# A change to a kernel

A Trainium2 kernel in raw Bass. Each change is traced through the code before it is run; then its result is given, and at the end why.

## The inputs

From the reference program:

~~~python
D_MODEL = 1024
BATCH = 1
SEQ = 256
DEPTH = 2
HEAD_DIM = 64
MOBA_HEADS = 8
MOBA_BLOCK = 256
MOBA_TOPK = 3
SB_HEADS = 8
MLA_HEADS = 8
MLA_Q_LORA = 256
MLA_KV_LORA = 128
MLA_NOPE = 64
MLA_ROPE = 32
MLA_V = 64
MLA_QK = MLA_NOPE + MLA_ROPE
ROPE_THETA = 500000.0
PARTIAL_ROT = HEAD_DIM // 4
Q_BLOCK = 128
D_FF = 2816
N_BRANCH = 3
BRANCH_W = 512
N_SUB = 3
EPS = 1e-6
MOBA_W = MOBA_HEADS * HEAD_DIM
SB_W = SB_HEADS * HEAD_DIM
SPLIT_1 = 3 * MOBA_W
SPLIT_2 = SPLIT_1 + 3 * SB_W
SPLIT_3 = SPLIT_2 + MLA_Q_LORA
SPLIT_4 = SPLIT_3 + MLA_KV_LORA
SPLIT_5 = SPLIT_4 + MLA_ROPE
N_IN = SPLIT_5 + N_BRANCH * D_MODEL
CHUNK = 64
N_MIXERS = 2
N_LAYERS_A = (DEPTH + 1) // 2
N_LAYERS_B = DEPTH // 2
A_HEADS = 8
A_HEAD_DIM = 64
A_V_DIM = 2 * A_HEAD_DIM
T5_BUCKETS = 32
T5_MAX_DIST = 1024
B_HEADS = 16
B_HEAD_DIM = D_MODEL // B_HEADS
LEFT_CHUNKS = 8
BAND = (LEFT_CHUNKS + 1) * CHUNK
MAX_REL = 256
N_EXPERTS = 16
N_GROUPS = 4
E_PER_GROUP = N_EXPERTS // N_GROUPS
TOPK_GROUPS = 1
def setup_inputs(seed=0):
    out = dict(first_inputs(seed))
    for name, value in second_inputs(seed + 1).items():
        if name != "x":
            out[name + "_2"] = value
    return out
def setup_inputs(seed=0):
    import zlib
    import numpy as np
    out = dict(_drawn_inputs(seed))
    spreads = {}
    factors = {'mla_q_norm': 3.23,
     'ada_b_2': 4.241,
     'norm_mix_g_2': 8.0,
     'norm_ffn_g_2': 3.979,
     't5_bias_2': 3.646,
     'a_q_gain_2': 8.0,
     'a_k_gain_2': 8.0,
     'a_lambda_2': 3.836,
     'a_subln_g_2': 8.0,
     'b_q_gain_2': 8.0,
     'b_k_gain_2': 8.0,
     'b_rel_bias_2': 8.0}
    for name, (base, spread) in spreads.items():
        noise = np.random.default_rng([zlib.crc32(name.encode()), seed]).standard_normal(out[name].shape)
        drawn = base * np.exp(spread * noise) if base else spread * noise
        out[name] = __import__('jax').numpy.asarray(drawn.astype(out[name].dtype))
    for name, factor in factors.items():
        out[name] = (out[name] * factor).astype(out[name].dtype)
    return out
~~~

## The kernel

This version passes the check below. Parts that the changes do not touch are left out, as marked.

~~~python
from contextlib import ExitStack
import math
import numpy as np
import concourse.bass as bass
from concourse import mybir
F32 = mybir.dt.float32
F32R = mybir.dt.float32r
ACT = mybir.ActivationFunctionType
ALU = mybir.AluOpType
AX = mybir.AxisListType.X
P = 128
S = 256
NT = S // P
D = 1024
KT = D // P
DEPTH = 2
FF = 2816
HD = 64
# ... lines 19 to 24 left out
EXP, EF = 16, 512
GROUPS = 4
# ... lines 27 to 29 left out
BLK = 256
CW = 2048
SLOTS = 64
# ... lines 33 to 43 stand in the diff
MOE_BLOCKS = EXP * EF // BLK
PROJ_W = 6 * 512 + QL + KVL + ROPE
MQ, MK = 1536, 2304
# ... lines 47 to 70 left out
    at = {}
    def use(*what):
        at[what] = len(at)
# ... lines 74 to 90 left out
        self.turns = {s: [] for s in range(slots)}
# ... lines 92 to 105 left out
        return dict(n=16, u=len(self.tr_at) + 2, th=4, tf=2 + (4 if y else 0), req=4 + y, src=4 + y, sq=4 + y, po=3, hu=9, fo=3,
                    sc=16, mx=16, pr=16, ov=self.slots)
# ... lines 108 to 117 left out
for _name, _w in (("ident", P), ("ones", P), ("tri", P), ("before", P), ("slots", P), ("twin", SLOTS), ("causal", 384), ("strict", 384),
                  ("cos_p", NT * 8), ("sin_p", NT * 8), ("cos_m", NT * 16), ("sin_m", NT * 16),
                  ("rank", NT * EXP), ("grank", NT * GROUPS)):
    CONST[_name] = (_at, _at + _w)
    _at += _w
# ... lines 123 to 129 stand in the diff
N_VEC = _at
def make_plan():
    steps = []
    for l in range(DEPTH):
        steps += [("norm", 3 * l), ("ffn", 3 * l, FFN_BLOCKS, None), ("resid", 3 * l)]
# ... lines 135 to 142 left out
    at = dict.fromkeys(kinds, 0)
    plan = []
    for step in steps:
        plan.append((step, dict(at)))
        kind = step[0]
        uses = {
            "norm": dict(u=4, th=4, tf=4, req=NT, src=1),
            "mixer": dict(n=MIX_CHUNKS, u=len(MIX_TR), th=8, tf=2, req=1, src=1, sc=24, mx=16, pr=24, ov=24, st=8, mg=4,
                          po=6, hu=MIX_HALVES, fo=len(MIX_BLOCKS)),
            "out": dict(n=4, u=2, tf=2),
            "route": dict(u=3, th=1), "heads": (DIFF if step[1] == "a" else BAND).counts() if kind == "heads" else {},
            "backT": dict(u=4, th=4),
# ... lines 155 to 161 stand in the diff
            used = dict(req=NT if step[1] < 6 else 0)
        else:
            used = uses[kind]
        for name, c in used.items():
# ... lines 166 to 193 left out
MOE_TR = moe_events()
MOE_TURNS = 2 + len(MOE_TR)
def moe_up_at(n0, e, j):
# ... lines 197 to 210 stand in the diff
    unit_base = {k: FIRST_UNITS + FFN_UNITS * i for i, (k, _) in enumerate(dense_steps)}
    assert FIRST_UNITS + FFN_UNITS * len(dense_steps) == UNITS and FFN_BLOCKS == FFN_UNITS + 2
    assert block_order(FFN_BLOCKS)[0] == 2
    with ExitStack() as ctx:
        def sb(name, shape, dt=F32):
            return ctx.enter_context(nc.sbuf_tensor(name, shape, dt))
        def sem(name):
            return ctx.enter_context(nc.semaphore(name))
# ... lines 219 to 230 left out
        proj = sb("proj", [P, NT, PROJ_W])
# ... lines 232 to 240 left out
        qk = sb("qk", [P, 16, S])
# ... lines 242 to 244 left out
        hid_hi = yT_hi[:, 0:2, :].rearrange("p a s -> p (a s)")
        hid_lo = yT_lo[:, 0:2, :].rearrange("p a s -> p (a s)")
        tf_at = nc.sbuf_base
        tf = sb("tf", [P, 2, 512])
        prob = sb("prob", [P, 2, 384])
        soft_p = sb("soft_p", [P, 2, 384])
        mv = sb("mv", [P, NT, 512])
        z_mix = sb("z_mix", [P, NT, D])
        probT = pair[:].rearrange("p a t c -> p a (t c)")[:, :, 0:384]
# ... lines 254 to 267 stand in the diff
        nmax = sb("nmax", [P, 2, 2])
        rsum = sb("rsum", [P, 2, 2])
        rinv = sb("rinv", [P, 2, 2])
        lam = sb("lam", [P, 4 * HD])
        lam_s = sb("lam_s", [P, 4])
        rw = sb("rw", [P, KT * EXP])
        rw_hi = sb("rw_hi", [P, KT * EXP], F32R)
# ... lines 275 to 282 left out
        acc = ctx.enter_context(nc.psum_tensor("acc", [P, 4, 512], F32))
        gu = ctx.enter_context(nc.psum_tensor("gu", [P, 2, 512], F32))
        tr = ctx.enter_context(nc.psum_tensor("tr", [P, 2, 512], F32))
        h_banks = [acc[:, j, :] for j in range(4)] + [gu[:, j, :] for j in range(2)]
        landed = [sem(f"landed{i}") for i in range(STAGES)]
# ... lines 288 to 290 left out
        tr_full = sem("tr_full")
        tr_free = sem("tr_free")
# ... lines 293 to 320 left out
        bias_ld = [sem("bias_ld0"), sem("bias_ld1")]
        vec_ld = sem("vec_ld")
        ld = sem("ld")
# ... lines 324 to 335 stand in the diff
        count_ready = sem("count_ready")
        pick_ready = sem("pick_ready")
        both_ready = sem("both_ready")
        rwhi_ready = sem("rwhi_ready")
        rw_ready = sem("rw_ready")
        lam_dot = sem("lam_dot")
        lam_exp = sem("lam_exp")
        mh_ready = sem("mh_ready")
        st_out = sem("st_out")
        N_LD = 5
# ... lines 346 to 349 left out
        ident, ones, tri = cst("ident"), cst("ones"), cst("tri")
        block = ctx.enter_context(nc.Block())
        @block.sync
        def _(sp):
            def chunk(n, i=0, rounds=1):
                if not isinstance(i, int) or n >= STAGES:
                    sp.wait_ge(chunk_ready, n + 1 - STAGES + STAGES * rounds * i)
                at = bass.ds(n + STAGES * rounds * i, 1)
                sp.dma_start(stage[:, n % STAGES, :], wstream[at].rearrange("a p c -> (a p) c")).then_inc(
                    landed[n % STAGES], 16)
            def ada_slice(unit, q, i=0):
                m = SLICES * unit + q
                if not isinstance(i, int) or m >= SLICES:
                    sp.wait_ge(slice_sum, m + 1 - SLICES + 2 * SLICES * i)
                at = bass.ds(m + 2 * SLICES * i, 1)
                sp.dma_start(ada_stage[:, q, :], ada_stream[at].rearrange("a p c -> (a p) c")).then_inc(
                    ada_landed[q], 16)
            def stream(n, end):
                turns = (end - n) // STAGES
                if turns > 1:
                    with sp.Fori(0, turns) as i:
                        for s in range(STAGES):
                            chunk(n + s, i)
# ... lines 373 to 384 stand in the diff
                    sp.wait_ge(x_ready, NT * k)
                    for q in range(SLICES):
                        ada_slice(unit_base[k], q)
                stream(n0 + 8, n0 + 12)
                with sp.Fori(0, (FFN_UNITS - 1) // 2) as i:
# ... lines 390 to 396 left out
            sp.wait_ge(x_ready, NT * NSUB)
# ... lines 398 to 400 left out
        def _(pool):
# ... lines 402 to 426 left out
        def _(act):
            ups = 0
            def hi(n, i=0, rounds=1):
                act.wait_ge(landed[n % STAGES], 16 * (n // STAGES + 1) + 16 * rounds * i)
                act.wait_ge(pe_used, n + 1 + STAGES * rounds * i)
                act.activation(w_hi[:, n % PARTS, :], stage[:, n % STAGES, :], ACT.Copy).then_inc(hi_ready, 1)
            def ahead(n):
                if n < n_chunks:
                    hi(n)
                    hi(n + 1)
            def own(ins):
                nonlocal ups
# ... lines 439 to 456 stand in the diff
                                         accum_out=ss[:, i:i + 1])
                    if i < len(srcs) - 1:
                        own(ins)
                ins.then_inc(rs_req, 1)
            def mean_square(b, t, src, at):
                if b["req"] + t:
                    act.wait_ge(rs_req, b["req"] + t)
                act.activation(pair[:].rearrange("p a t c -> p (a t c)"), src, ACT.Square, scale=D ** -0.5,
                               accum_out=ss[:, at:at + 1]).then_inc(rs_req, 1)
            def take_hi(b, rounds, dst, plain, width=512):
                for r in range(rounds):
                    if plain:
                        act.wait_ge(tr_full, b["u"] + r + 1)
                        src = tr[:, (b["u"] + r) % 2, :]
                    else:
                        act.wait_ge(tf_ready, b["tf"] + r + 1)
                        src = tf[:, (b["tf"] + r) % 2, :]
# ... lines 474 to 483 stand in the diff
                        act.wait_ge(hid_ready, g0 + g + 2 * i)
                    act.activation(pair[:, 0], gu[:, :, 0:BLK], ACT.Silu).then_inc(sg_ready, 1)
# ... lines 486 to 492 stand in the diff
                def block_(g, i=0):
                    hi(n0 + 3 * g - 1, i)
# ... lines 495 to 501 stand in the diff
                    block_(1 + peeled, i)
# ... lines 503 to 509 stand in the diff
                def copy_both(e, j):
                    act.wait_ge(chunk_ready, moe_up_at(n0, e, j) + 2)
                    act.activation(both[:, j, :], gu[:, j, :], ACT.Copy).then_inc(both_ready, 1)
                def silu(e):
                    u = u0 + MOE_TR["turn", e]
                    act.wait_ge(tr_full, u + 1)
                    act.activation(sgT[:], tr[:, u % 2, 0:4 * SLOTS], ACT.Silu).then_inc(sg_ready, 2)
                def y_high(e, h):
# ... lines 518 to 520 left out
                    act.wait_ge(tr_full, u + 1)
                    act.activation(y_parts[h][0][:], tr[:, u % 2, :], ACT.Copy,
                                   scale=slot_w[:, q % 2, e % 4:e % 4 + 1]).then_inc(th_ready, 1)
# ... lines 524 to 532 left out
                act.nop().then_inc(hi_ready, 3 * MOE_BLOCKS)
                ahead(n0 + 3 * MOE_BLOCKS)
            def moe_dense(b):
                n0, g0, u0 = b["n"], b["hid"], b["u"] + 2
                def silu(g, i=0):
# ... lines 538 to 540 left out
                    act.activation(pair[:, 0], gu[:, :, 0:BLK], ACT.Silu).then_inc(sg_ready, 1)
                def turn_hi(g, i=0):
                    act.wait_ge(tr_full, u0 + g + 1 + 2 * i)
                    dst = yT_hi[:, 2 * (g % 2):2 * (g % 2) + 2, :].rearrange("p a s -> p (a s)")
                    act.activation(dst, tr[:, (u0 + g) % 2, :], ACT.Copy).then_inc(th_ready, 1)
# ... lines 546 to 567 left out
            def heads(b, hd):
# ... lines 569 to 572 left out
                def used(c):
# ... lines 574 to 578 left out
                def square(i):
                    if i >= 2:
                        act.wait_ge(rs_req, b["req"] + i - 1)
                    if i < 4:
                        at, scale = 1024 * (i % 2) + 512 * (i // 2), HD ** -0.5
                    else:
                        act.wait_ge(o_free, b["ov"] + 4 * (i - 3))
                        at, scale = 512 * (i - 4), 128 ** -0.5
                    act.activation(tok[:, :, 512 * (i % 2):512 * (i % 2) + 512], proj[:, :, at:at + 512], ACT.Square,
                                   scale=scale).then_inc(sq_ready, 1)
# ... lines 589 to 592 left out
                def weights(a):
                    act.wait_ge(m_ready, b["mx"] + a + 1)
                    for q, (lo, w) in enumerate(((0, 128), (128, 256))):
                        ins = act.activation(prob[:, a % 2, lo:lo + w], prob[:, a % 2, lo:lo + w], ACT.Exp,
                                             bias=nmax[:, a % 2, q:q + 1], accum_out=rsum[:, a % 2, q:q + 1])
# ... lines 598 to 659 left out
            def mixer(b, l):
# ... lines 661 to 708 left out
                def weights(s_):
                    act.wait_ge(m_ready, b["mx"] + s_ + 1)
                    for q, (lo, w) in enumerate(((0, 128), (128, 256))):
                        ins = act.activation(prob[:, s_ % 2, lo:lo + w], prob[:, s_ % 2, lo:lo + w], ACT.Exp,
                                             bias=nmax[:, s_ % 2, q:q + 1], accum_out=rsum[:, s_ % 2, q:q + 1])
# ... lines 714 to 767 left out
            for step, b in plan:
                kind = step[0]
                if kind == "norm":
                    k = step[1]
                    for t in range(NT):
                        act.wait_ge(x_ready, NT * (k - 1) + t + 1) if k else act.wait_ge(ld, 16 * N_LD)
# ... lines 774 to 780 stand in the diff
                    most = act.value_load(fullest_i[0:1, 0:1], min_val=0, max_val=S)
                    with act.If(most <= SLOTS):
                        moe(b, l)
                    with act.Else():
                        moe_dense(b)
                        act.nop().then_inc(both_ready, 2 * EXP)
# ... lines 787 to 800 left out
                elif kind == "route":
                    act.wait_ge(tr_full, b["u"] + 1)
                    act.activation(tf[0:EXP, 0, 0:S], tr[0:EXP, b["u"] % 2, 0:S], ACT.Exp, scale=-1.0).then_inc(th_ready, 1)
                    for j in range(8):
                        act.wait_ge(h_full, 8 * step[1] + j + 1)
                        part, t, half = j // 4, j // 2 % 2, j % 2
                        act.activation((h_hi, h_lo)[part][:, t, half * 512:(half + 1) * 512], h_banks[j % 6],
                                       ACT.Copy).then_inc(h_ready, 1)
        @block.vector
        def _(dve):
            ups = 0
            turn, per_turn = 0, 0
            def own(ins):
                nonlocal ups
                ups += 1
                ins.then_inc(dve_up, 1)
                dve.wait_ge(dve_up, ups + per_turn * turn)
            def lo(n, i=0, rounds=1):
                dve.wait_ge(hi_ready, n + 1 + STAGES * rounds * i)
                dve.tensor_tensor(w_lo[:, n % PARTS, :], stage[:, n % STAGES, :], w_hi[:, n % PARTS, :].bitcast(F32),
                                  ALU.subtract).then_inc(chunk_ready, 1)
            def ahead(n):
                if n < n_chunks:
                    lo(n)
                    lo(n + 1)
            def flat(ap):
                return ap.rearrange("p a b -> p (a b)")
            def take_lo(b, rounds, dst_hi, dst_lo, cols=None, width=(512, 512, 512, 512)):
                def rest(r):
                    dve.wait_ge(th_ready, b["th"] + r + 1)
# ... lines 831 to 835 left out
                for r in range(rounds):
                    if cols:
                        dve.wait_ge(tr_full, b["u"] + r + 1)
                        if r >= 2:
                            dve.wait_ge(tr_free, b["u"] + r + 1)
                        for a in range(width[r] // S):
                            c0, c1, op1 = cols(2 * r + a)
                            ins = dve.tensor_scalar(tf[:, (b["tf"] + r) % 2, a * S:(a + 1) * S],
                                                    tr[:, (b["u"] + r) % 2, a * S:(a + 1) * S], c0, c1, ALU.mult, op1)
                        ins.then_inc(tf_ready, 1)
                        if r:
                            rest(r - 1)
                    else:
# ... lines 849 to 897 stand in the diff
                dve.tensor_tensor(rw_lo[:], rw[:], rw_hi[:].bitcast(F32), ALU.subtract).then_inc(rw_ready, 1)
                lam4 = lam[:].rearrange("p (a b e) -> p a b e", a=2, b=2)
                dots = rope_t[:, 0, :].rearrange("p (a e) -> p a e", a=2)
                own(dve.tensor_tensor(dots, lam4[:, :, 0, :], lam4[:, :, 1, :], ALU.mult))
                dve.tensor_reduce(lam_s[:, 0:2], dots, AX, ALU.add).then_inc(lam_dot, 1)
# ... lines 903 to 925 stand in the diff
                else:
                    own(ins)
            def ffn(b, k, nb):
# ... lines 929 to 955 stand in the diff
                    silu(g - 1, i)
                    add(2)
                    lo(n0 + 3 * g, i)
                    add(3)
# ... lines 960 to 979 stand in the diff
                u0 = b["u"] + 2
                def select(q):
                    places = cst("slots")[:, 0:SLOTS].unsqueeze(1).to_broadcast([P, 2, SLOTS])
# ... lines 983 to 987 left out
                def take(what, dst):
                    u = u0 + MOE_TR[what]
                    dve.wait_ge(tr_full, u + 1)
                    dve.tensor_copy(dst, tr[:, u % 2, 0:dst.shape[-1]]).then_inc(tr_free, 1)
                def gathered(q, i):
                    take(("g", q, i), flat(got[q % 2][:, 2 * i:2 * i + 2, :]))
                def extra(e):
                    for what in moe_extra(e):
# ... lines 996 to 999 left out
                        elif what[0] == "pick":
                            _, q, x = what
# ... lines 1002 to 1004 left out
                def hidden(e):
                    u = u0 + MOE_TR["turn", e]
                    dve.wait_ge(sg_ready, b["hid"] + 2 * (e + 1))
                    dve.tensor_tensor(hidT[:], sgT[:], tr[:, u % 2, 4 * SLOTS:8 * SLOTS], ALU.mult).then_inc(tr_free, 1)
                def y_low(e, h):
                    u, q = u0 + MOE_TR["y", e, h], e // 4
                    dve.wait_ge(th_ready, th0 + 2 * e + h + 1)
                    dve.scalar_tensor_tensor(y_parts[h][1][:], tr[:, u % 2, :], slot_w[:, q % 2, e % 4:e % 4 + 1],
                                             y_parts[h][0][:].bitcast(F32), ALU.mult, ALU.subtract).then_inc(tr_free, 1)
# ... lines 1014 to 1126 left out
                    dve.tensor_copy(probT[:, s_ % 2, :], turned("turn", s_)[:, 0:384]).then_inc(tr_free, 1)
# ... lines 1128 to 1376 left out
            for step, b in plan:
# ... lines 1378 to 1434 left out
                elif kind == "route":
# ... lines 1436 to 1438 left out
                    pairs = rt[:, 7, :]
# ... lines 1440 to 1491 left out
        def _(pe):
# ... lines 1493 to 1500 left out
            def columns(n, dst, k0, kts, first, last, width=512, src=(hT_hi, hT_lo), i=0, pitch=512):
# ... lines 1502 to 1522 left out
            def turn(u, srcs, i=0, per=0, scaled=None):
                if scaled is None:
                    pe.wait_ge(tr_free, u + 1 + per * i)
                else:
                    pe.wait_ge(tf_ready, scaled)
                for j, src in enumerate(srcs):
                    rows_ = src.shape[-1]
                    ins = pe.transpose(tr[0:rows_, u % 2, j * P:(j + 1) * P], src, ident)
                ins.then_inc(tr_full, 1)
            def gate_row(b, u, tf0=None):
                tf0 = b["tf"] if tf0 is None else tf0
                for r in range(2):
                    pe.wait_ge(tf_ready, tf0 + r + 1)
                    pe.wait_ge(tr_free, u + r + 1)
                    pe.matmul(tr[:, (u + r) % 2, :], ones, tf[:, (tf0 + r) % 2, :], start=True,
                              stop=True).then_inc(tr_full, 1)
# ... lines 1539 to 1545 stand in the diff
                    columns(n, lambda t: gu[:, t, :], 4 * half, 4, half == 0, half == 1, i=i)
# ... lines 1547 to 1584 stand in the diff
                u0 = b["u"] + 2
                def bank(what):
                    u = u0 + MOE_TR[what]
                    pe.wait_ge(tr_free, u + 1)
                    return tr[:, u % 2, :]
                def taken(what):
                    pe.wait_ge(tr_free, u0 + MOE_TR[what] + 1 + 2)
                def gather(q, i):
# ... lines 1593 to 1599 left out
                    ins.then_inc(tr_full, 1)
                def extra(e):
                    for what in moe_extra(e):
                        if what[0] == "g":
                            gather(*what[1:])
                        elif what[0] == "pick":
# ... lines 1606 to 1609 left out
                            ins.then_inc(tr_full, 1)
                        else:
# ... lines 1612 to 1617 left out
                            ins.then_inc(tr_full, 1)
# ... lines 1619 to 1738 left out
                def u_of(*what):
                    return b["u"] + hd.tr_at[what]
# ... lines 1741 to 1852 left out
            def mixer(b, l):
                n0, f0, o0 = b["n"], b["fo"], b["ov"]
                c0 = 6 * 512
                def u_of(*what):
                    return b["u"] + MIX_TR[what]
# ... lines 1858 to 2014 left out
                copied("yT", 1, 1)
                for s_ in range(SLOT_HEADS, len(MIX_FILL)):
# ... lines 2017 to 2031 stand in the diff
                    pe.wait_ge(src_ready, b["src"] + 1)
                    for r in range(4):
                        u = b["u"] + r
                        pe.wait_ge(tf_ready, b["tf"] + r - 1) if r >= 2 else pe.wait_ge(tr_free, u + 1)
# ... lines 2036 to 2038 left out
                        ins.then_inc(tr_full, 1)
                elif kind == "ffn" and not step[3]:
                    ffn(b, step[2], step[1])
                elif kind == "ffn":
# ... lines 2043 to 2047 left out
                    with pe.Else():
                        moe_dense(b)
                        pe.wait_ge(tr_full, b["u"] + 2 + MOE_BLOCKS)
                        pe.nop().then_inc(tr_full, MOE_TURNS - MOE_BLOCKS - 2)
# ... lines 2052 to 2098 left out
def constants():
    c = np.zeros((P, N_CONST), np.float32)
    def put(name, v):
        c[:, CONST[name][0]:CONST[name][1]] = np.asarray(v, np.float32).reshape(P, -1)
    r = np.arange(P)
    put("ident", np.eye(P))
    put("ones", np.ones((P, P)))
    put("tri", (r[:, None] >= r[None, :]))
    put("before", (r[:, None] < r[None, :]))
    put("slots", np.tile(r, (P, 1)))
    put("twin", np.concatenate([np.eye(SLOTS), np.eye(SLOTS)], 0))
    keep = r[None, :] <= r[:, None]
    put("causal", np.where(np.concatenate([keep, np.ones((P, P), bool), keep], 1), 0.0, -BIG))
    keep = r[:, None] < r[None, :]
    put("strict", np.where(np.concatenate([keep, np.ones((P, P), bool), keep], 1), 0.0, -BIG))
    for name, rot in (("p", ROT), ("m", ROPE)):
        inv = np.power(np.float32(THETA), -np.arange(0, rot, 2, dtype=np.float32) / np.float32(rot)).astype(np.float32)
        ang = np.arange(S, dtype=np.float32)[:, None] * inv[None, :]
        for f, fn in (("cos", np.cos), ("sin", np.sin)):
            put(f"{f}_{name}", fn(ang).astype(np.float32).reshape(NT, P, rot // 2).transpose(1, 0, 2))
    put("rank", np.tile(np.arange(EXP, 0, -1), (P, NT)))
    put("grank", np.tile(np.arange(GROUPS, 0, -1), (P, NT)))
    return c
# ... lines 2122 to 2131 left out
def weight_stream(a):
    n_chunks = make_plan()[-1][1]["n"]
    w = np.zeros((n_chunks, P, CW), np.float32)
    at = 0
    def tiles(m, kt, width):
        return m.reshape(kt, P, width).transpose(1, 0, 2)
    def add(block, pitch=None):
        nonlocal at
        kt, width = block.shape[1], block.shape[2]
        pitch = pitch or width
        w[at].reshape(P, CW)[:, :kt * pitch].reshape(P, kt, pitch)[:, :, :width] = block
        at += 1
    def ffn(blocks):
        held = None
        for g, u, d in blocks:
            for half in range(2):
                r = slice(512 * half, 512 * half + 512)
                add(np.concatenate([tiles(g[r], 4, BLK), tiles(u[r], 4, BLK)], 2))
            if held is not None:
                add(held)
            held = tiles(d, 2, D)
        add(held)
# ... lines 2154 to 2156 left out
    def col_blocks(m, width=512):
        for half in range(2):
            add(tiles(m[512 * half:512 * half + 512], 4, width), 512)
    for l in range(DEPTH):
        dense_ffn(l, 0)
        w_in = a["mix_w_in"][l]
        def columns(c, part, width=512):
# ... lines 2164 to 2172 left out
        for what in MIX_FILL:
            if what[0] == "J":
                columns(512 * what[1], what[2])
            elif what[0] == "G":
                _, n, half, part = what
                columns(PROJ_W + n * D + half * 512, part)
            else:
                _, n, half = what
# ... lines 2181 to 2184 left out
    for l, which in enumerate("ab"):
# ... lines 2186 to 2189 left out
        for e in range(EXP + 1):
            for j in range(2):
                if e < EXP:
                    for half in range(2):
                        r, c = slice(512 * half, 512 * half + 512), slice(BLK * j, BLK * j + BLK)
                        add(np.concatenate([tiles(a["moe_w_gate_2"][l, e][r, c], 4, BLK),
                                            tiles(a["moe_w_up_2"][l, e][r, c], 4, BLK)], 2))
                if e and j == 0:
                    for half in range(2):
                        add(tiles(a["moe_w_down_2"][l, e - 1][:, 512 * half:512 * half + 512], 4, 512))
    assert at == n_chunks, (at, n_chunks)
# ... lines 2201 to 2215 stand in the diff
    put("post", a["norm_post"])
    put("q_norm", a["mla_q_norm"])
    put("kv_norm", a["mla_kv_norm"])
    for name, src in (("a_q", "a_q_gain_2"), ("a_k", "a_k_gain_2"), ("b_q", "b_q_gain_2"), ("b_k", "b_k_gain_2")):
        put(name, np.tile(a[src][0], 2))
    put("subln", a["a_subln_g_2"])
    return v
def kernel(**inputs):
    import concourse.bacc as _bacc
    from concourse.bass_utils import run_bass_kernel_spmd as _run
    a = {k: np.asarray(v) for k, v in inputs.items()}
# ... lines 2227 to 2233 stand in the diff
    }
    arrays = {k: np.ascontiguousarray(v) for k, v in arrays.items()}
    nc = _bacc.Bacc("TRN2", target_bir_lowering=False, num_devices=1, dynamic_dma_scratch_size=1024)
# ... lines 2237 to 2241 left out
~~~

## The check

Each version is built for the chip and then run in the instruction-level simulator with its race detector on. The run must end, and the outputs must be finite and agree with the reference within bounds. A version can fail by a data race, a semaphore race, a deadlock, NaN or inf, wrong values, a read of memory that it has not written, or a refusal by the build. The simulator fills memory that was never written with NaN and refuses most reads of bytes that still belong to an earlier tile.

## Change 1, to the kernel above

~~~diff
--- before.py
+++ after.py
@@ -33,11 +33,11 @@
 STAGES = 6
 PARTS = 3
 NVEC = DEPTH * 9 + DEPTH * 6
-UW = 768
-UC = UW // P
-UNITS = NVEC * D // UW
-FIRST_UNITS = 3 * D // UW
-SLICES = 4
+SLICES = 3
+UC = 2 * SLICES
+UNITS = NVEC * KT // UC
+FIRST_UNITS = 3 * KT // UC
+NORM_SLICES = KT
 FFN_UNITS = 9
 NSUB = DEPTH * 3 + DEPTH * 2
 FFN_BLOCKS = FF // BLK
@@ -123,7 +123,7 @@
 N_CONST = _at
 VEC = {}
 _at = 0
-for _name, _w in (("c", KT), ("c_2", KT), ("ada_b", NVEC * KT), ("pre", NSUB * KT), ("post", DEPTH * 3 * KT),
+for _name, _w in (("ada_b", NVEC * KT), ("pre", NSUB * KT), ("post", DEPTH * 3 * KT),
                   ("q_norm", DEPTH * 2), ("kv_norm", DEPTH), ("a_q", 1), ("a_k", 1), ("subln", 1), ("b_q", 1), ("b_k", 1)):
     VEC[_name] = (_at, _at + _w)
     _at += _w
@@ -155,7 +155,7 @@
         }
         if kind == "ffn":
             nb = step[2]
-            used = dict(n=3 * nb, u=nb + 2 + (0 if step[3] else FFN_UNITS), th=nb, tf=2, hid=nb)
+            used = dict(n=3 * nb, u=nb + 2, th=nb, tf=2, hid=nb)
             if step[3]:
                 used.update(u=MOE_TURNS)
         elif kind == "resid":
@@ -197,14 +197,12 @@
     return n0 + 2 * j if e == 0 else n0 + 6 * e - 2 + 4 * j
 def moe_down_at(n0, e, h):
     return n0 + 6 * e + (6 if e < EXP - 1 else 4) + h
-def ffn_order(start, units):
-    if not units:
-        return (lambda g: start + 2 + g), None, 2
-    return (lambda g: start + 2 + (g if g < 2 else 2 * g - 2)), (lambda g: start + 2 + 2 * g - 1), 4
+def hidden_turn(start, g):
+    return start + (g if g < 2 else g + 2)
 def block_order(nb):
     peeled = 1 if nb % 2 == 0 else 2
     return peeled, (nb - 1 - peeled) // 2
-def build(nc, wstream, ada_stream, xin, const_in, vec_in, bgate_in, lam_in, rbias_in, t5_in, rel_in, rw_in, out):
+def build(nc, wstream, ada_stream, c_in, xin, const_in, vec_in, bgate_in, lam_in, rbias_in, t5_in, rel_in, rw_in, out):
     plan = make_plan()
     n_chunks = plan[-1][1]["n"]
     dense_steps = [(step[1], b["n"]) for step, b in plan if step[0] == "ffn" and not step[3]]
@@ -254,14 +252,11 @@
         bias_in = proj[:, :, 3072:3456]
         rope_t = soft_p[:].rearrange("p a c -> p (a c)")[:, 0:512].rearrange("p (i w) -> p i w", i=4)
         both = pair[:].rearrange("p a t c -> p a (t c)")
-        ada_stage = proj[:].rearrange("p t c -> p (t c)")[:, 0:SLICES * 2 * UW].rearrange("p (q c) -> p q c", q=SLICES)
-        ada_acc = qk[:, 0:6, :].rearrange("p a s -> p (a s)").rearrange("p (b c) -> p b c", b=2)
+        ada_stage = proj[:].rearrange("p t c -> p (t c)")[:, 0:SLICES * 2 * D].rearrange("p (q c) -> p q c", q=SLICES)
         const = sb("const", [P, N_CONST])
         vec = sb("vec", [P, N_VEC])
         mod = sb("mod", [P, NVEC, KT])
-        c_act = sb("c_act", [P, 2 * KT])
-        c_unit = sb("c_unit", [P, UNITS, KT])
-        c_tmp = sb("c_tmp", [P, 2 * KT])
+        c_row = sb("c_row", [P, D])
         ss = sb("ss", [P, 64])
         rs = sb("rs", [P, 64])
         mhalf = sb("mhalf", [P, 64])
@@ -324,12 +319,12 @@
         act_up = sem("act_up")
         dve_up = sem("dve_up")
         pool_up = sem("pool_up")
-        c_exp = sem("c_exp")
+        c_ld = sem("c_ld")
+        c_ready = sem("c_ready")
         ada_landed = [sem(f"ada_landed{q}") for q in range(SLICES)]
-        half_sum = sem("half_sum")
         slice_sum = sem("slice_sum")
         sq_ready = sem("sq_ready")
-        ada_sum = sem("ada_sum")
+        ada_done = sem("ada_done")
         h_full = sem("h_full")
         h_ready = sem("h_ready")
         sent_ready = sem("sent_ready")
@@ -373,12 +368,12 @@
                     n += turns * STAGES
                 for m in range(n, end):
                     chunk(m)
-            for unit in range(FIRST_UNITS + 1):
-                for q in range(SLICES):
-                    ada_slice(unit, q)
-                    if unit >= FIRST_UNITS - 1 and q % 4 < 3:
-                        chunk(3 * (unit - FIRST_UNITS + 1) + q)
-            n = STAGES
+            n = 0
+            for m in range((FIRST_UNITS + 1) * SLICES):
+                ada_slice(m // SLICES, m % SLICES)
+                if m >= NORM_SLICES - 3 and n < 8:
+                    chunk(n)
+                    n += 1
             for k, n0 in dense_steps:
                 stream(n, n0 + 8)
                 if k:
@@ -439,18 +434,15 @@
                 ups += 1
                 ins.then_inc(act_up, 1)
                 act.wait_ge(act_up, ups)
+            act.dma_start(z_mix[:, 0, :], c_in[0].partition_broadcast(P)).then_inc(c_ld, 16)
             act.dma_start(vec[:], vec_in).then_inc(vec_ld, 16)
             act.dma_start(const[:], const_in).then_inc(ld, 16)
             act.dma_start(x[:], xin.rearrange("(t p) d -> p t d", p=P)).then_inc(ld, 16)
             act.dma_start(rw[:], rw_in).then_inc(ld, 16)
             act.dma_start(rbias[:], rbias_in.partition_broadcast(P)).then_inc(ld, 16)
             act.dma_start(lam[:], lam_in.partition_broadcast(P)).then_inc(ld, 16)
-            act.wait_ge(vec_ld, 16)
-            act.activation(c_tmp[:], vec[:, 0:2 * KT], ACT.Exp, scale=-1.0).then_inc(c_exp, 1)
-            act.wait_ge(ld, 16 * N_LD)
-            act.activation(rw_hi[:], rw[:], ACT.Copy).then_inc(rwhi_ready, 1)
-            act.wait_ge(lam_dot, 1)
-            act.activation(lam_s[:, 2:4], lam_s[:, 0:2], ACT.Exp).then_inc(lam_exp, 1)
+            act.wait_ge(c_ld, 16)
+            act.activation(c_row[:], z_mix[:, 0, :], ACT.Silu).then_inc(c_ready, 1)
             def squares(b, srcs):
                 for i, (src, width) in enumerate(srcs):
                     ins = act.activation(tok[:, i % 2, 0:width], src, ACT.Square, scale=width ** -0.5,
@@ -474,10 +466,18 @@
                     w = width[r] if isinstance(width, tuple) else width
                     d = dst[:, 2 * r:2 * r + w // S, :].rearrange("p a s -> p (a s)")
                     act.activation(d, src[:, 0:w], ACT.Copy).then_inc(th_ready, 1)
-            def ffn(b, nb, units):
+            def ffn(b, nb, k):
                 peeled, turns = block_order(nb)
                 n0, g0 = b["n"], b["hid"]
-                u_of, _, per_turn = ffn_order(b["u"], units)
+                if k == 0:
+                    act.activation(rw_hi[:], rw[:], ACT.Copy).then_inc(rwhi_ready, 1)
+                    act.wait_ge(lam_dot, 1)
+                    act.activation(lam_s[:, 2:4], lam_s[:, 0:2], ACT.Exp).then_inc(lam_exp, 1)
+                if k == 2:
+                    act.dma_start(z_mix[:, 0, :], c_in[1].partition_broadcast(P)).then_inc(c_ld, 16)
+                if k == 3:
+                    act.wait_ge(c_ld, 32)
+                    act.activation(z_mix[:, 1, :], z_mix[:, 0, :], ACT.Silu).then_inc(c_ready, 1)
                 def silu(g, i=0):
                     act.wait_ge(pe_used, n_b(g) + 1 + PARTS + STAGES * i)
                     if not isinstance(i, int) or g >= 1:
@@ -486,7 +486,7 @@
                 def n_b(g):
                     return n0 + 1 if g == 0 else n0 + 3 * g
                 def turn_hi(g, u, i=0):
-                    act.wait_ge(tr_full, u + 1 + per_turn * i)
+                    act.wait_ge(tr_full, u + 1 + 2 * i)
                     if not isinstance(i, int) or g >= 1:
                         act.wait_ge(pe_used, n0 + 3 * g + 1 + 1 + PARTS + STAGES * i)
                     act.activation(hid_hi, tr[:, u % 2, :], ACT.Copy).then_inc(th_ready, 1)
@@ -495,7 +495,7 @@
                     silu(g - 1, i)
                     hi(n0 + 3 * g, i)
                     hi(n0 + 3 * g + 1, i)
-                    turn_hi(g - 1, u_of(g - 1), i)
+                    turn_hi(g - 1, hidden_turn(b["u"], g - 1), i)
                 for g in range(1, 1 + peeled):
                     block_(g)
                 with act.Fori(0, turns) as i:
@@ -503,7 +503,7 @@
                     block_(2 + peeled, i)
                 silu(nb - 1)
                 hi(n0 + 3 * nb - 1)
-                turn_hi(nb - 1, u_of(nb - 1))
+                turn_hi(nb - 1, hidden_turn(b["u"], nb - 1))
                 ahead(n0 + 3 * nb)
             def moe(b, l):
                 n0, u0 = b["n"], b["u"] + 2
@@ -774,7 +774,7 @@
                         mean_square(b, t, x[:, t, :], t)
                     take_hi(b, 4, hT_hi, False)
                 elif kind == "ffn" and not step[3]:
-                    ffn(b, step[2], True)
+                    ffn(b, step[2], step[1])
                 elif kind == "ffn":
                     l = (step[1] - 3 * DEPTH) // 2
                     act.wait_ge(count_ready, l + 1)
@@ -849,49 +849,42 @@
                         rest(r)
                 if cols:
                     rest(rounds - 1)
-            def gate_row(b, k, u, between=None, tf0=None):
-                dve.wait_ge(tr_free, u + 2)
-                tf0 = b["tf"] if tf0 is None else tf0
+            def gate_factors(k, tf0):
                 for r in range(2):
                     for j in range(4):
                         ins = dve.tensor_scalar(tf[:, (tf0 + r) % 2, j * P:(j + 1) * P], ident,
                                                 mod[:, 3 * k + 2, 4 * r + j:4 * r + j + 1], None, ALU.mult)
                     ins.then_inc(tf_ready, 1)
-                if between:
-                    between()
+            def gate_copies(u):
                 for r in range(2):
                     dve.wait_ge(tr_full, u + r + 1)
                     dve.tensor_copy(tok[:, 0, r * 512:(r + 1) * 512], tr[:, (u + r) % 2, :]).then_inc(tr_free, 1)
+            def gate_row(b, k, u, between=None, tf0=None):
+                dve.wait_ge(tr_free, u + 2)
+                gate_factors(k, b["tf"] if tf0 is None else tf0)
+                if between:
+                    between()
+                gate_copies(u)
             dve.nop().then_inc(tr_free, 2)
-            dve.wait_ge(vec_ld, 16)
-            dve.wait_ge(c_exp, 1)
-            own(dve.tensor_scalar(c_tmp[:], c_tmp[:], 1.0, None, ALU.add))
-            own(dve.reciprocal(c_tmp[:], c_tmp[:]))
-            own(dve.tensor_tensor(c_act[:], c_tmp[:], vec[:, 0:2 * KT], ALU.mult))
-            split_at = DEPTH * 9 * D // UW
-            for u_from, u_to, c0 in ((0, split_at, 0), (split_at, UNITS, KT)):
-                ins = dve.tensor_copy(c_unit[:, u_from:u_to, :],
-                                      c_act[:, c0:c0 + KT].unsqueeze(1).to_broadcast([P, u_to - u_from, KT]))
-            own(ins)
-            mod_flat, c_flat = flat(mod[:]), flat(c_unit[:])
+            mod_flat = flat(mod[:])
             mods = mod[:].rearrange("p (k v) c -> p k v c", v=3)
-            def ada_add(unit, k, i=0):
+            def ada_column(unit, k, i=0):
                 q, j = k // 2, k % 2
-                m, total = SLICES * unit + q, ada_acc[:, unit % 2, :]
                 if j == 0:
                     dve.wait_ge(ada_landed[q], 16 * (unit + 1) + 32 * i)
-                w = ada_stage[:, q, j * UW:(j + 1) * UW]
-                at = KT * unit + k
-                c = c_flat[:, at:at + 1] if isinstance(i, int) else c_flat[:, bass.ds(at + 2 * KT * i, 1)]
+                w, at = ada_stage[:, q, j * D:(j + 1) * D], UC * unit + k
+                dst = mod_flat[:, at:at + 1] if isinstance(i, int) else mod_flat[:, bass.ds(at + 2 * UC * i, 1)]
+                ins = dve.scalar_tensor_tensor(w, w, 1.0, c_row[:], ALU.mult, ALU.mult, accum_out=dst)
                 if j:
-                    dve.wait_ge(half_sum, m + 1 + 2 * SLICES * i)
-                elif not isinstance(i, int) or m:
-                    dve.wait_ge(slice_sum, m + 2 * SLICES * i)
-                if k == 0:
-                    ins = dve.tensor_scalar(total, w, c, None, ALU.mult)
+                    ins.then_inc(slice_sum, 1)
+            def ada_bias(at, width, i=0):
+                dve.wait_ge(slice_sum, (at + width) // 2 + 2 * SLICES * i)
+                base = VEC["ada_b"][0] + at
+                if isinstance(i, int):
+                    dst, bias = mod_flat[:, at:at + width], vec[:, base:base + width]
                 else:
-                    ins = dve.scalar_tensor_tensor(total, w, c, total, ALU.mult, ALU.add)
-                ins.then_inc(slice_sum if j else half_sum, 1)
+                    dst, bias = mod_flat[:, bass.ds(at + 2 * UC * i, width)], vec[:, bass.ds(base + 2 * UC * i, width)]
+                dve.tensor_tensor(dst, dst, bias, ALU.add).then_inc(ada_done, 1)
             def side_constants():
                 dve.wait_ge(ld, 16 * N_LD)
                 dve.wait_ge(rwhi_ready, 1)
@@ -903,23 +896,28 @@
                 dve.wait_ge(lam_exp, 1)
                 own(dve.tensor_tensor(lam_s[:, 0:1], lam_s[:, 3:4], lam_s[:, 2:3], ALU.subtract))
                 own(dve.tensor_scalar(lam_s[:, 0:1], lam_s[:, 0:1], -0.2, None, ALU.add))
-            for unit in range(FIRST_UNITS):
-                dve.wait_ge(ada_sum, unit + 1)
-                for k in range(KT):
-                    ada_add(unit, k)
-                if unit == 0:
-                    side_constants()
-            dve.wait_ge(ada_sum, FIRST_UNITS + 2)
-            n_first = FIRST_UNITS * UC
-            own(dve.tensor_tensor(mod_flat[:, 0:n_first], acc[:, 0, 0:n_first],
-                                  vec[:, VEC["ada_b"][0]:VEC["ada_b"][0] + n_first], ALU.add))
-            ahead(0)
+            dve.wait_ge(c_ready, 1)
+            for m in range(NORM_SLICES):
+                if m == NORM_SLICES - 1:
+                    lo(0)
+                for j in range(2):
+                    ada_column(m // SLICES, 2 * (m % SLICES) + j)
+            dve.wait_ge(vec_ld, 16)
+            ada_bias(0, 2 * NORM_SLICES)
+            dve.wait_ge(ld, 16 * N_LD)
+            def late_gate():
+                ada_bias(2 * NORM_SLICES, KT)
+                dve.wait_ge(ada_done, 2)
+                gate = mods[:, 0, 2, :]
+                own(dve.scalar_tensor_tensor(gate, gate, 1.0, vec[:, VEC["post"][0]:VEC["post"][0] + KT], ALU.add, ALU.mult))
+                own(dve.tensor_scalar(gate, gate, 0.5, None, ALU.mult))
             def factors(k):
                 scale, gate = mods[:, k, 1, :], mods[:, k, 2, :]
                 def gain(name):
                     return vec[:, VEC[name][0] + k * KT:VEC[name][0] + (k + 1) * KT]
+                dve.wait_ge(ada_done, 2 + 4 * k if k else 1)
                 ins = dve.scalar_tensor_tensor(scale, scale, 1.0, gain("pre"), ALU.add, ALU.mult)
-                if k < 6:
+                if 0 < k < 6:
                     own(dve.scalar_tensor_tensor(gate, gate, 1.0, gain("post"), ALU.add, ALU.mult))
                     if k % 3 != 1:
                         own(dve.tensor_scalar(gate, gate, 0.5, None, ALU.mult))
@@ -929,27 +927,24 @@
                 peeled, turns = block_order(nb)
                 n0, g0, th0 = b["n"], b["hid"], b["th"]
                 sg, hid = pair[:, 0], pair[:, 1]
-                u_of, u_unit, per_turn_u = ffn_order(b["u"], True)
                 def silu(g, i=0):
                     dve.wait_ge(sg_ready, g0 + g + 1 + 2 * i)
                     dve.tensor_tensor(hid, sg, gu[:, :, BLK:2 * BLK], ALU.mult).then_inc(hid_ready, 1)
                 def turn_lo(g, i=0):
                     dve.wait_ge(th_ready, th0 + g + 1 + 2 * i)
-                    dve.tensor_tensor(hid_lo, tr[:, u_of(g) % 2, :], hid_hi.bitcast(F32),
+                    dve.tensor_tensor(hid_lo, tr[:, hidden_turn(b["u"], g) % 2, :], hid_hi.bitcast(F32),
                                       ALU.subtract).then_inc(tr_free, 1)
-                def take_unit(g, i=0):
-                    at = UC * (unit_base[k] + g - 2)
-                    dve.wait_ge(tr_full, u_unit(g) + 1 + per_turn_u * i)
-                    if isinstance(i, int):
-                        dst, bias = mod_flat[:, at:at + UC], vec[:, VEC["ada_b"][0] + at:VEC["ada_b"][0] + at + UC]
-                    else:
-                        dst = mod_flat[:, bass.ds(at + 2 * UC * i, UC)]
-                        bias = vec[:, bass.ds(VEC["ada_b"][0] + at + 2 * UC * i, UC)]
-                    dve.tensor_tensor(dst, tr[:, u_unit(g) % 2, 0:UC], bias, ALU.add).then_inc(tr_free, 1)
                 def block_(g, i=0):
-                    def add(*tiles):
-                        for c in tiles if g >= 2 else ():
-                            ada_add(unit_base[k] + g - 2, c, i)
+                    def add(*columns):
+                        for c in columns:
+                            if g >= 2:
+                                ada_column(unit_base[k] + g - 2, c, i)
+                            elif k == 0:
+                                at = 2 * NORM_SLICES + c
+                                ada_column(at // UC, at % UC)
+                    if g == 2:
+                        dve.wait_ge(tr_free, b["u"] + 2)
+                        gate_factors(k, b["tf"])
                     add(0)
                     lo(n0 + 3 * g - 1, i)
                     add(1)
@@ -960,20 +955,33 @@
                     lo(n0 + 3 * g + 1, i)
                     add(4)
                     turn_lo(g - 1, i)
+                    if g == 2:
+                        gate_copies(b["u"] + 2)
                     add(5)
-                    if g >= 3:
-                        take_unit(g - 1, i)
-                    add(6, 7)
-                gate_row(b, k, b["u"])
-                for g in range(1, 1 + peeled):
+                    if g >= 2:
+                        ada_bias(UC * (unit_base[k] + g - 2), UC, i)
+                    elif k == 0:
+                        add(6, 7)
+                        late_gate()
+                if k == 0:
+                    lo(1)
+                    side_constants()
+                first, pairs = 1 + peeled, turns
+                for g in range(1, first):
                     block_(g)
-                with dve.Fori(0, turns) as i:
-                    block_(1 + peeled, i)
-                    block_(2 + peeled, i)
+                if k == 3:
+                    block_(first)
+                    dve.wait_ge(c_ready, 2)
+                    own(dve.tensor_copy(c_row[:], z_mix[:, 1, :]))
+                    first, pairs = first + 1, turns - 1
+                with dve.Fori(0, pairs) as i:
+                    block_(first, i)
+                    block_(first + 1, i)
+                if k == 3:
+                    block_(nb - 1)
                 silu(nb - 1)
                 lo(n0 + 3 * nb - 1)
                 turn_lo(nb - 1)
-                take_unit(nb - 1)
                 ahead(n0 + 3 * nb)
             def moe(b, k, l):
                 n0, th0 = b["n"], b["th"]
@@ -1539,7 +1547,6 @@
             def ffn(b, nb, k=None):
                 peeled, turns = block_order(nb)
                 n0, g0 = b["n"], b["hid"]
-                u_of, u_unit, per_turn = ffn_order(b["u"], k is not None)
                 def up(n, half, g, i=0):
                     if half == 0:
                         pe.wait_ge(hid_ready, g0 + g + 2 * i)
@@ -1547,38 +1554,27 @@
                 def turn_hidden(g, i=0):
                     hid = pair[:, 1]
                     pe.wait_ge(hid_ready, g0 + g + 1 + 2 * i)
-                    turn(u_of(g), [hid[:, t, c * P:(c + 1) * P] for c in range(2) for t in range(NT)], i, per_turn)
+                    turn(hidden_turn(b["u"], g), [hid[:, t, c * P:(c + 1) * P] for c in range(2) for t in range(NT)], i, 2)
                 def down(n, g, first=False, last=False, i=0):
-                    pe.wait_ge(tr_free, u_of(g) + 1 + 2 + per_turn * i)
+                    pe.wait_ge(tr_free, hidden_turn(b["u"], g) + 1 + 2 + 2 * i)
                     rows(n, lambda k, t: tuple(v[:, (2 * k + t) * P:(2 * k + t + 1) * P] for v in (hid_hi, hid_lo)),
                          first, last, i)
-                def sum_unit(g, i=0):
-                    unit, u = unit_base[k] + g - 2, u_unit(g)
-                    pe.wait_ge(slice_sum, SLICES * (unit + 1) + 2 * SLICES * i)
-                    pe.wait_ge(tr_free, u + 1 + per_turn * i)
-                    for j in range(UC):
-                        ins = pe.matmul(tr[:, u % 2, j:j + 1], ada_acc[:, unit % 2, j * P:(j + 1) * P], ones[:, 0:1],
-                                        start=True, stop=True)
-                    ins.then_inc(tr_full, 1)
                 def block_(g, i=0):
                     up(n0 + 3 * g - 1, 0, g, i)
                     turn_hidden(g - 1, i)
-                    if k is not None and g >= 3:
-                        sum_unit(g - 1, i)
                     up(n0 + 3 * g, 1, g, i)
+                    if g == 2:
+                        gate_row(b, b["u"] + 2)
                     down(n0 + 3 * g + 1, g - 1, isinstance(i, int) and g == 1, False, i)
                 for half in range(2):
                     pe.wait_ge(tr_free, b["u"] + 2 * half)
                     up(n0 + half, half, 0)
-                gate_row(b, b["u"])
                 for g in range(1, 1 + peeled):
                     block_(g)
                 with pe.Fori(0, turns) as i:
                     block_(1 + peeled, i)
                     block_(2 + peeled, i)
                 turn_hidden(nb - 1)
-                if k is not None:
-                    sum_unit(nb - 1)
                 down(n0 + 3 * nb - 1, nb - 1, False, True)
             def moe(b, l):
                 n0 = b["n"]
@@ -2017,15 +2013,7 @@
                     for t in range(NT):
                         fill(s_, t)
             pe.nop().then_inc(pe_used, PARTS)
-            pe.nop().then_inc(ada_sum, 2)
             pe.wait_ge(ld, 16 * N_LD)
-            for unit in range(FIRST_UNITS):
-                pe.wait_ge(slice_sum, SLICES * (unit + 1))
-                for j in range(UC):
-                    at = unit * UC + j
-                    ins = pe.matmul(acc[:, 0, at:at + 1], ada_acc[:, unit % 2, j * P:(j + 1) * P], ones[:, 0:1],
-                                    start=True, stop=True)
-                ins.then_inc(ada_sum, 1)
             for step, b in plan:
                 kind = step[0]
                 if kind == "norm":
@@ -2201,15 +2189,13 @@
     return w
 def modulation_stream(a):
     w = np.concatenate([a[name][l] for name in ("ada_w", "ada_w_2") for l in range(DEPTH)], 1)
-    w = w.reshape(SLICES, 2, P, UNITS, UW).transpose(3, 0, 2, 1, 4)
-    return w.reshape(UNITS * SLICES, P, 2 * UW)
+    w = w.T.reshape(UNITS * SLICES, 2, P, D).transpose(0, 2, 1, 3)
+    return w.reshape(UNITS * SLICES, P, 2 * D)
 def column_vectors(a):
     v = np.zeros((P, N_VEC), np.float32)
     def put(name, *parts):
         cols = np.concatenate([np.asarray(p).reshape(-1, P).T for p in parts], 1)
         v[:, VEC[name][0]:VEC[name][1]] = cols
-    put("c", a["c"])
-    put("c_2", a["c_2"])
     put("ada_b", a["ada_b"], a["ada_b_2"])
     second = [p for l in range(DEPTH) for p in (a["norm_mix_g_2"][l], a["norm_ffn_g_2"][l])]
     put("pre", a["norm_pre"], *second)
@@ -2227,7 +2213,8 @@
     t5_win, rel_win = bias_windows(a)
     rw = a["router_w_2"].reshape(KT, P, EXP).transpose(1, 0, 2).reshape(P, KT * EXP)
     arrays = {
-        "wstream": weight_stream(a), "ada_stream": modulation_stream(a), "x_in": a["x"][0], "const_in": constants(), "vec_in": column_vectors(a),
+        "wstream": weight_stream(a), "ada_stream": modulation_stream(a),
+        "c_in": np.stack([np.asarray(a["c"]).reshape(D), np.asarray(a["c_2"]).reshape(D)]), "x_in": a["x"][0], "const_in": constants(), "vec_in": column_vectors(a),
         "bgate_in": a["mix_b_gate"].reshape(DEPTH, 3 * D), "lam_in": a["a_lambda_2"].reshape(4 * HD),
         "rbias_in": a["router_bias_2"], "t5_in": t5_win, "rel_in": rel_win,
         "rw_in": rw,
~~~

### Trace

1. Hunks in order.
   - Constants: SLICES=3, UC=6, UNITS=30*8//6=40, FIRST_UNITS=4, NORM_SLICES=8.
   - `VEC` drops `c` and `c_2`. The plan's ffn `u` becomes nb+2. `hidden_turn` replaces `ffn_order`. `build` gains `c_in`.
   - SBUF: `ada_stage` is re-cut, `c_row` is added, and `ada_acc`, `c_act`, `c_unit` and `c_tmp` go.
   - Semaphores: `c_ld`, `c_ready` and `ada_done` are added; `c_exp`, `half_sum` and `ada_sum` go.
   - SP: the prologue interleaves 15 slices with chunks 0..7.
   - ACT: Silu of `c` through `z_mix`; `rw_hi` and `lam_s` work moves into ffn k=0; second `c` at k=2 and k=3; turn indices.
   - DVE: gate row split in two, `ada_column`, `ada_bias`, `late_gate`, `factors`, reordered ffn blocks.
   - PE: `sum_unit` and the first sums go; the gate row moves to block 2.
   - Host: transposed `ada_stream`, and a `c_in` array.

2. Layout. `w.T.reshape(120, 2, P, D).transpose(0, 2, 1, 3)` puts output feature (2m+j)*128+p in slice m, half j, partition p. `ada_column` writes column `UC * unit + k` with k=2q+j, and 6*unit+2q+j = 2m+j. The bias and the readers of `mod` use the same column order. A slice is 2048 wide, so the stage spans 6144 of 2*3488=6976 columns, as 4*1536 did. The contraction runs along the free dimension with `c_row` the same on all partitions. Consistent.

3. SP prologue. Does it deadlock? `ada_slice` m waits slice_sum >= m-2.
   - Chunks 0..7 follow m=5..12. Chunk 0 needs sum 3, chunk 2 (m=7) needs sum 5, chunk 5 (m=10) needs sum 8.
   - Chunk 6 (m=11) needs sum 9 and chunk_ready 1. Chunk 7 (m=12) needs sum 10 and chunk_ready 2.
   - DVE consumes slices 0..6, runs `lo(0)`, then takes slice 7, reaching sum 8. `lo(0)` needs hi of chunk 0, issued at sum 3.
   - In ffn k=0, `lo(1)` runs, then block 1: column 16, `lo(2)`, column 17 (sum 9), silu, column 18, `lo(3)`, column 19 (sum 10), `lo(4)`, columns 20 and 21 (11), columns 22 and 23 (12). Slice 11 needs sum 9 and is out before column 22.
   - Block 2 takes column 24 from slice 12, issued at sum 10. `lo(5)` has its chunk, and `lo(6)` and `lo(7)` find chunks 6 and 7.
   No cycle. The SP loop body (lines 390 to 396) is left out; the printed lead-in `stream(n0 + 8, n0 + 12)` reaches chunk n0+11 on chunk_ready n0+6, met by `lo(n0+5)` in block 2.

4. Do two DMAs share `ada_landed[q]` in flight? The next use of q waits for the slice three earlier, whose consumer had waited for landing. The in-place write to `w` is covered by the same increment, so the stage cannot be overwritten early.

5. Same-engine read after write on `mod`. The Trainium skill (VectorE: DVE Perf Modes) says the DRAIN does not make such a read safe, so a semaphore must stand between. `ada_bias` waits slice_sum `(at + width) // 2`: for 0/16 it is 8, for 16/8 it is 12, for unit U it is 3(U+1), and 6 more per turn. Only j=1 increments, but the same page's queue is strict FIFO by the skill's TensorE text, and the printed `gate_factors` signals a group by its last member as well. `ada_done` then gates the readers: after unit U its value is U-1. `factors(k)` needs U=4k+3, giving 4k+2, the coded number. Available totals are 11, 20, 29 and 38 after the four dense ffns; k=2 needs 10, k=3 needs 14, k=6 needs 26, k=9 needs 38. All reachable.

6. First gate. `factors(0)` leaves the gate alone and closes with `own(ins)` through the else. `late_gate` adds the bias, waits ada_done 2, applies post gain and 0.5, each with `own`. `gate_factors` reads it in block 2. For k%3 != 1 the old code also halved, so the value agrees.

7. `tr` turns. Hidden 0 and 1 use u and u+1, the gate uses u+2 and u+3, hidden 2..10 use u+4..u+12: 13 = nb+2.
   - PE in block 2: hidden 1 at u+1, second up, then `gate_row`. r=0 needs tr_free u+3 (turn_lo(0)); r=1 needs u+4 (turn_lo(1)).
   - DVE runs `turn_lo(1)` before `gate_copies`, and `lo(6)` for the second up earlier still.
   - Hidden 2 needs u+5, the first gate copy. ACT's `turn_hi(2)` waits tr_full u+5.
   - Middle turn: g=3 at i=1 is block 5, whose turn_lo waits add 2 and keep bank parity. Last: `turn_hi(10)` at u+12.
   Every bank rewrite follows its reader, and no PE write meets a read of the same bank.

8. `tf` and `tok`. `gate_factors` overwrites `tf` after norm's `rest` has waited on `th_ready`, so ACT's read is over. The copies follow tr_full, so PE has read `tf`.

9. Switch of `c`. Bases are 4, 13, 22 and 31. The second family starts at column 144, unit 24. At k=3, block 2 is unit 22, block 3 is unit 23, then `c_row` changes, then block 4 is unit 24. With peeled=2 and turns=4, `pairs`=3 covers blocks 4..9 and `block_(nb - 1)` is 10. The copy waits c_ready 2 and ends in `own`; earlier readers of `c_row` were waited for by `ada_bias`.

10. Can `z_mix` be in use? ACT issues the second load at k=2 after norm 2 waited x_ready 4, past sublayer 1. It waits c_ld 32 at k=3, and the c_ld 16 wait preceded the second DMA, so the counts cannot mix. The result is read before mixer k=4. Whether resid of k=2 touches `z_mix` stands in left-out lines.

11. Moved side work. ACT copies `rw` after norm 0 waited `ld`, then waits `lam_dot`. DVE does `lo(1)`, waits `rwhi_ready`, raises `lam_dot`, then waits `lam_exp`. ACT's hi for chunks 0 and 1 is in left-out lines, needed there by the old `ahead(0)` too. The exchange completes. `vec_ld` and `ld` are both waited for on DVE before first use of `vec` and `ident`. PE keeps its `ld` wait.

12. Legality and space. All `ada_column` operands are fp32 SBUF; `accum_out` is a [P,1] column, at a register offset in loops. The Trainium skill does not say how `scalar_tensor_tensor` reduces into it; a sum is needed. SBUF grows by 4096-1408-64=2624 bytes per partition; the total cannot be formed here. Semaphores fall by one.

13. Weighing. No printed line gives a race, cycle or stale read. The riskiest new access is the accumulated column read by `ada_bias`, closed by `dve.wait_ge(slice_sum, (at + width) // 2 + 2 * SLICES * i)`. Remaining doubt rests on hidden uses of `z_mix` and on the accumulating form. The forecast is a pass.

Verdict before the run: it passes the check (chance of passing: 80 in 100).

### Result

The version passed the check. It also gave the right result on a Trainium2 chip.

## Why change 1 passed

A near version deadlocked:

~~~text
DeadlockException: Deadlock detected!
simulate(): machine quiescent with 21 timeline(s) still parked — deadlock:
  core 0 I-1030: parked on SemWait { wait: SyncWait { sync_type: semaphore, id: 164, ant_name: Some("lam_dot"), wait_mode: sem_ge_imm, wait_value: Some(1), wait_reg: None }, receive_overhead_ns: 8 }
  core 0 I-3205: parked on SemWait { wait: SyncWait { sync_type: semaphore, id: 107, ant_name: Some("hi_ready"), wait_mode: sem_ge_imm, wait_value: Some(1), wait_reg: None }, receive_overhead_ns: 7 }
[cut]
~~~

From that version to this one:

~~~diff
--- before.py
+++ after.py
@@ -444,8 +444,4 @@
             act.wait_ge(c_ld, 16)
             act.activation(c_row[:], z_mix[:, 0, :], ACT.Silu).then_inc(c_ready, 1)
-            act.wait_ge(ld, 16 * N_LD)
-            act.activation(rw_hi[:], rw[:], ACT.Copy).then_inc(rwhi_ready, 1)
-            act.wait_ge(lam_dot, 1)
-            act.activation(lam_s[:, 2:4], lam_s[:, 0:2], ACT.Exp).then_inc(lam_exp, 1)
             def squares(b, srcs):
                 for i, (src, width) in enumerate(srcs):
@@ -474,4 +470,8 @@
                 peeled, turns = block_order(nb)
                 n0, g0 = b["n"], b["hid"]
+                if k == 0:
+                    act.activation(rw_hi[:], rw[:], ACT.Copy).then_inc(rwhi_ready, 1)
+                    act.wait_ge(lam_dot, 1)
+                    act.activation(lam_s[:, 2:4], lam_s[:, 0:2], ACT.Exp).then_inc(lam_exp, 1)
                 if k == 2:
                     act.dma_start(z_mix[:, 0, :], c_in[1].partition_broadcast(P)).then_inc(c_ld, 16)
~~~

The easiest place to break was the order of two exchanges between ACT and DVE. DVE now runs `lo(0)` inside the slice loop, under `if m == NORM_SLICES - 1`, and this waits for hi_ready 1. Only later, in ffn k=0 after `lo(1)`, does it call `side_constants()`, which raises `lam_dot`.

The near version kept `act.wait_ge(lam_dot, 1)` in the ACT prologue, after the Silu of `c`, the wait for `ld` and the copy of `rw`. ACT issues in program order, so it reached no `hi(0)` while parked there. DVE could not pass `lo(0)` to reach the `lam_dot` increment. The message shows both ends: I-1030 parked on `lam_dot` for 1, and I-3205 parked on `hi_ready` for 1. That I-1030 is ACT's and I-3205 is DVE's follows from the code, which prints one such wait for each; the message names no engine.

The `if k == 0:` block at the head of ACT's `ffn` breaks the cycle. ACT issues its first high parts, passes norm 0, and only then waits for `lam_dot`. By then nothing DVE needs before raising it is behind that wait: `rwhi_ready` is raised one line earlier. Norm 0's wait for `ld` replaces the removed one for `rw`.

The deciding rule comes from the code: a wait on one in-order queue must not stand ahead of the increment that the other queue needs before it can raise what that wait waits for.

The trace in hindsight. The forecast was right. Step 11 decided it: it found that ACT copies `rw` after norm 0, that DVE does `lo(1)`, waits for `rwhi_ready` and raises `lam_dot`, and that the exchange completes. Step 3 supplied the other half, `lo(0)` before slice 7. The trace did not say that the move into ffn is what prevents a cycle with `hi_ready`. Steps 3, 10 and 11 leaned on left-out lines for the SP loop, the uses of `z_mix` and the place of ACT's first `hi`. Step 12 left open how `accum_out` reduces. The pass settles these for the simulator, and the correct result on the chip supports the summing form there.

To carry over. When a change moves one engine's first weight-split step ahead of its setup exchange, list the waits and increments of both engines in program order. Check that the partner's setup wait does not stand before the increment that the moved step needs.
